# A change to a kernel

A Trainium2 kernel in raw Bass. Each change is traced through the code before it is run; then its result is given, and at the end why.

## The inputs

From the reference program:

~~~python
D_MODEL = 1024
BATCH = 1
SEQ = 256
DEPTH = 2
CONV_CH = 512
N_HEADS = 8
HEAD_DIM = 64
ATTN_CH = N_HEADS * HEAD_DIM
D_MIX = CONV_CH + ATTN_CH
D_IN = 2 * CONV_CH + 3 * ATTN_CH
CONV_K = 31
GRID_W = 64
WIN_R = 8
WIN_C = 16
Q_CB = 16
N_CB = GRID_W // Q_CB
BAND_C = Q_CB + WIN_C
D_FF = 2816
N_EXPERTS = 8
TOP_K = 2
D_FF_EXPERT = 3584
MOE_BLK = 128
N_DENSE = (DEPTH + 1) // 2
N_MOE = DEPTH // 2
D_PLE = 256
LN_EPS = 1e-5
DEEPNORM_ALPHA = (2.0 * DEPTH) ** 0.25
DEEPNORM_BETA = (8.0 * DEPTH) ** -0.25
CTX_LEN = 256
ATT_HEADS = 8
ATT_KV_HEADS = 2
ATT_HEAD_DIM = 64
ATT_WIDTH = ATT_HEADS * ATT_HEAD_DIM
KV_WIDTH = ATT_KV_HEADS * ATT_HEAD_DIM
WINDOW = 128
BLOCK = 128
ROPE_BASE = 10000.0
M_HEADS = 4
M_HEAD_DIM = 128
M_WIDTH = M_HEADS * M_HEAD_DIM
CONV_K_2 = 5
CHUNK = 128
N_DIR = 2
MIX_WIDTH = ATT_WIDTH + M_WIDTH
EPS = 1e-6
IN_COLS = 2 * ATT_WIDTH + 2 * KV_WIDTH + 5 * M_WIDTH + 2 * N_DIR * M_HEADS
_drawn_inputs = setup_inputs
def setup_inputs(seed=0):
    out = dict(first_inputs(seed))
    for name, value in second_inputs(seed + 1).items():
        if name != "x":
            out[name + "_2"] = value
    return out
def setup_inputs(seed=0):
    import zlib
    import numpy as np
    out = dict(_drawn_inputs(seed))
    spreads = {}
    factors = {'b_in': 4.811,
     'conv_b': 4.771,
     'conv_ln_g': 8.0,
     'conv_ln_b': 8.0,
     'rpb': 8.0,
     'ple_gate_b': 8.0,
     'b_ada_2': 5.401,
     'norm_g_2': 8.0,
     'conv_b_2': 176.654,
     'sink_2': 8.0,
     'head_g_2': 8.0,
     'final_g_2': 23.657}
    for name, (base, spread) in spreads.items():
        noise = np.random.default_rng([zlib.crc32(name.encode()), seed]).standard_normal(out[name].shape)
        drawn = base * np.exp(spread * noise) if base else spread * noise
        out[name] = __import__('jax').numpy.asarray(drawn.astype(out[name].dtype))
    for name, factor in factors.items():
        out[name] = (out[name] * factor).astype(out[name].dtype)
    return out
~~~

## The kernel

This version passes the check below. Parts that the changes do not touch are left out, as marked.

~~~python
from contextlib import ExitStack
import numpy as np
import concourse.bass as bass
from concourse import mybir
F32 = mybir.dt.float32
ALU = mybir.AluOpType
ACT = mybir.ActivationFunctionType
AX = mybir.AxisListType
P = 128
T = 256
TT = T // P
D = 1024
KC = D // P
DEPTH = 2
# ... lines 15 to 23 left out
D_FF = 2816
EXPERTS = 8
# ... lines 26 to 28 left out
ALPHA = (2.0 * DEPTH) ** 0.25
# ... lines 30 to 37 left out
GW = UC // KC
SLOTS = 6
MOE_SLOTS = 12
GROUPS_DENSE = D_FF // GW
GROUPS_EXPERT = D_FFE // GW
UNITS_IN = 10
UNITS_ADA = 3 * D // GW
UNITS_OUT = D // GW
# ... lines 46 to 59 stand in the diff
OUTS = [n for n in NORMS if not n.startswith("conv")]
def moe_order():
    for n in range(STEPS + 1):
        c, i = divmod(n, 3)
        if n < STEPS:
            for k in range(2):
                for r in (1 + n // GROUPS_EXPERT, 5 + n // GROUPS_EXPERT):
                    yield r, 3 * (n % GROUPS_EXPERT) + k
        if i == 0:
            if c:
                yield 4, 3 * (c - 1) + 2
            if c < CELLS:
                yield 0, 3 * c
                yield 0, 3 * c + 1
        elif i == 1:
            yield 4, 3 * c
            yield 4, 3 * c + 1
            yield 0, 3 * c + 2
# ... lines 78 to 83 stand in the diff
        if n < MOE_START:
            slot = n % SLOTS
        elif n < MOE_END:
            slot = (n - MOE_START) % MOE_SLOTS
        else:
            slot = (n - MOE_END) % SLOTS
        count, last = had.get(slot, (0, -1))
# ... lines 91 to 105 left out
def param_columns():
    c = Columns()
    c.add("ln_in_g", KC), c.add("ln_in_b", KC)
    for l in range(DEPTH):
        for name, n in (("b_a", CC), ("b_g", CC), ("b_q", CC), ("b_k", CC), ("conv_w", CC * CONV_K),
                        ("conv_b", CC), ("conv_ln_g", CC), ("conv_ln_b", CC), ("b_out", KC), ("ln1_g", KC),
                        ("ln1_b", KC), ("ple_gate_b", KC), ("ln2_g", KC), ("ln2_b", KC), ("b_v", CONV_CH),
# ... lines 113 to 127 left out
PC, CN = param_columns(), const_columns()
def build(nc, weights, params, consts, x_t, ctx_t, p_t, rel, out):
    with ExitStack() as ctx:
# ... lines 131 to 133 left out
        par = sb("par", [P, PC.n])
        con = sb("con", [P, CN.n])
        xc = sb("xc", [P, KC, 2 * T])
        small = sb("small", [P, 400])
        crowded = ctx.enter_context(nc.sbuf_tensor("crowded", [P, EXPERTS + 1], mybir.dt.int32))
# ... lines 139 to 141 left out
        def carver(space, limit):
            at = [0]
            def carve(*shape):
                n = int(np.prod(shape))
                v = space[:, at[0]:at[0] + n]
                at[0] += n
                assert at[0] <= limit, at[0]
                names = "abcd"[:len(shape)]
                if len(shape) > 1:
                    v = v.rearrange(f"p ({' '.join(names)}) -> p {' '.join(names)}",
                                    **{k: s for k, s in zip(names[1:], shape[1:])})
                return v
            return carve
        cut = carver(small, 400)
# ... lines 156 to 165 left out
        cut = carver(work, WORK)
        cen, sq = cut(KC, T), cut(KC, T)
        res, mix1, ple = cut(KC, T), cut(KC, T), cut(KC, T)
        h_tok = cut(TT, D)
# ... lines 170 to 173 left out
        p_sb = cut(DEPTH, 2, T)
        act_sb, silu_sb = cut(2, 2, T), cut(2, 2, T)
        cond_row = cut(2, T)
        std1, rstd1, sig_sb = cut(T), cut(T), cut(2, T)
# ... lines 178 to 181 left out
        def slot_view(slot):
            return ring[:, slot, :] if slot < SLOTS else extra[slot - SLOTS]
# ... lines 184 to 197 stand in the diff
        slot_of, gate, counts = by_expert[:, 0:2], by_expert[:, 2:4], by_expert[:, 5]
        cut = carver(work, WORK)
# ... lines 200 to 222 left out
        cut = carver(work[:, pre_at:pre_at + 8 * 2 * SEG2], 8 * 2 * SEG2)
        amask, decay = cut(8, P), cut(8, P)
        num, first_inter_s = cut(M_HEADS, M_DH + 1), cut(M_HEADS, M_DH + 1)
        cut = carver(work[:, aq_at:aq_at + 2560], 2560)
# ... lines 227 to 229 left out
        inter_s = (first_inter_s, last_inter_s)
        names = """weights_used inputs_loaded late_loaded rel_loaded rel_ready out_stored
# ... lines 232 to 238 stand in the diff
            first_silu first_weighted first_act first_added little_copied little_silu little_act little_added
            late_gates late_row late_row_out late_h late_silu late_weighted late_act late_down late_added
# ... lines 241 to 250 left out
        bank_full = [ctx.enter_context(nc.semaphore(f"bank_full{i}")) for i in range(8)]
# ... lines 252 to 257 left out
        def normk(name):
            return NORMS.index(name) + 1
        def chunks_of(name):
            return CC if name.startswith("conv") else KC
        def before(name):
            return sum(chunks_of(n) for n in NORMS[:NORMS.index(name)])
        def outk(name, chunk=KC - 1):
            return OUTS.index(name) * KC + chunk + 1
        def source(name, c):
            if name.startswith("ln1"):
                return s["mix_added"], KC * int(name[-1]) + c + 1
# ... lines 269 to 300 left out
        def _(eng):
# ... lines 302 to 304 left out
            release, held = [0], [0]
            def fill(key, bank, read_by):
                if readers[bank] is not None:
                    eng.wait_ge(*readers[bank])
                count[bank] += 1
                placed[key] = (bank, count[bank])
                readers[bank] = read_by
                return ps[:, bank, :]
# ... lines 313 to 320 left out
            def mm(o, lhs, rhs, start, stop, **kw):
                ins = eng.matmul(o, lhs, rhs, start=start, stop=stop, **kw)
                if release[0]:
                    ins.then_inc(s["weights_used"], int(release[0]))
                    release[0] = 0
                return ins
            def norm(name, src, chunks, n, centred=True, bank=0):
                k, base = normk(name), before(name)
# ... lines 329 to 337 left out
                for c in range(chunks):
                    eng.wait_ge(s["norm_squared"], base + c + 1)
                    last = mm(o[:, 0:n], ones, b[:, c, 0:n], c == 0, c == chunks - 1)
                last.then_inc(bank_full[bank + 1], 1)
            fresh = [None]
            def chunk_ready(c):
                if fresh[0] is not None:
                    eng.wait_ge(s["norm_out"], outk(fresh[0], c))
                    if fresh[0].startswith("rms"):
                        eng.wait_ge(s["norm_out_a"], KC * int(fresh[0][-1]) + c + 1)
                    if c == KC - 1:
                        fresh[0] = None
            def features(w, col, o, src, n, kc=KC, wide=GW):
                for c in range(kc):
                    if kc == KC:
                        chunk_ready(c)
                    last = mm(o, w[:, c * wide + col:c * wide + col + P], src[:, c, 0:n], c == 0, c == kc - 1)
                return last
# ... lines 356 to 360 left out
            def block1_projection(l):
                fresh[0] = "in" if l == 0 else "ln2_0"
                for j in range(CC):
# ... lines 364 to 366 left out
                    features(w, P, o[:, T:2 * T], xc, T).then_inc(bank_full[j % 4], 1)
                for j in range(CC):
# ... lines 369 to 371 left out
                    features(w, P, o[:, T:2 * T], xc, T).then_inc(bank_full[4 + j % 4], 1)
                for j in range(2):
# ... lines 374 to 376 left out
                    tokens(w, GW, o[:, T:2 * T], xc, 1).then_inc(bank_full[4 + j], 1)
# ... lines 378 to 430 left out
            def block1_out(l):
                eng.wait_ge(s["conv_mixed"], CC * (l + 1))
                eng.wait_ge(s["nbr_out"], CC * (l + 1))
                for c in range(KC):
# ... lines 435 to 437 left out
                    o = fill(("mix", l, c), b, (s["mix_biased"], KC * l + c + 1))
                    features(w, (c % 2) * P, o[:, 0:T], mix1, T).then_inc(bank_full[b], 1)
            def ple_products(l):
                eng.wait_ge(s["late_loaded"], 16 * N_LATE)
                w = next_unit()
                for c in range(KC):
                    if c % 2 == 0:
                        o = fill(("ple", l, c // 2), 2 + c // 2, (s["ple_copied"], 4 * l + c // 2 + 1))
# ... lines 446 to 453 stand in the diff
                    b = 4 + c % 4
                    o = fill(("pgate", l, c), b, (s["ple_gate"], KC * l + c + 1))
                    features(w, (c % 2) * P, o[:, 0:T], xc, T).then_inc(bank_full[b], 1)
            def router():
                o = fill(("logits",), 0, (s["logits_out"], 1))
                for t in range(TT):
                    for c in range(KC):
                        last = mm(o[:, t * 8:t * 8 + 8], xc[:, c, t * P:t * P + P],
                                  par[:, PC("w_router", c * EXPERTS, EXPERTS)], c == 0, c == KC - 1)
                last.then_inc(bank_full[0], 1)
            def places():
                eng.wait_ge(s["chosen_out"], 1)
                o = fill(("places",), 0, (s["places_out"], 1))
# ... lines 467 to 471 left out
            def turn_tokens():
                for t in range(TT):
                    for half in range(2):
                        b = 2 * t + half
                        o = fill(("htok", t, half), b, (s["h_turned"], b + 1))
                        for c in range(4):
                            last = eng.transpose(o[:, c * P:c * P + P], xc[:, 4 * half + c, t * P:t * P + P], ident)
                        last.then_inc(bank_full[b], 1)
            def moe():
                G = GROUPS_EXPERT
                order = moe_order()
                def take(rank, unit, beside=False):
                    assert next(order) == (rank, unit)
                    return next_unit(beside)
# ... lines 486 to 549 left out
                def first_down(c):
                    eng.wait_ge(s["first_act"], c + 1)
                    w = take(0, 3 * c + 2)
                    for part in range(4):
                        b = 5 + part % 2
                        o = fill(("first_y", c, part), b, (s["first_added"], 4 * c + part + 1))
                        for f in range(2):
                            for k in range(2):
                                at = k * D + (2 * part + f) * P
                                last = mm(o[:, f * T:f * T + T], w[:, at:at + P], act_sb[:, c % 2, k, :], k == 0, k == 1)
                        last.then_inc(bank_full[b], 1)
                def little_up(c):
                    o = fill(("little_h", c), 7, (s["little_copied"], c + 1))
                    for k in range(2):
                        w = take(4, 3 * c + k)
                        for f in range(KC):
                            q = f % 4
                            last = mm(o[COL * q:COL * q + COL, k * GW:(k + 1) * GW], xg[:, f, PAIRS * P:SEL],
# ... lines 568 to 576 left out
                def little_down(c):
                    eng.wait_ge(s["little_act"], c + 1)
                    w = take(4, 3 * c + 2)
                    o = fill(("little_y", c), 7, (s["little_added"], c + 1))
                    for q in range(4):
                        half, k = divmod(q, 2)
# ... lines 583 to 588 stand in the diff
                    final = pair == PAIRS - 1
                    for part in range(4):
                        b = (5, 6, 2, 3)[part] if final else 5 + part % 2
                        o = fill(("scatter", pair, part), b, (s["scattered"], 4 * pair + part + 1))
                        for f in range(2):
                            c = 2 * part + f
                            last = mm(o[:, f * T:f * T + T], y_sb[:, c * P:c * P + P], sel_t[:, pair, :], True, not final)
                            if final:
                                own = slice(64 * (c // 4), 64 * (c // 4) + 64)
                                last = mm(o[:, f * T:f * T + T], little_y[own, (c % 4) * P:(c % 4) * P + P],
                                          sel_t[own, PAIRS, :], False, True)
                        last.then_inc(bank_full[b], 1)
                gather()
                for n in range(STEPS + 1):
# ... lines 603 to 615 left out
                    else:
                        little_fold(c)
                        if c in (5, 9):
# ... lines 619 to 624 stand in the diff
                is_over = eng.value_load(crowded[0:1, EXPERTS:EXPERTS + 1], min_val=0, max_val=1)
                with eng.If(is_over != 0):
                    for r in readers:
                        eng.wait_ge(*r)
                    with eng.Fori(0, EXPERTS - 1) as it:
# ... lines 630 to 632 left out
                        for g in range(G):
                            for k in range(2):
                                eng.wait_ge(late_in[k], 16 * G * it + 16 * (g + 1))
                                for half in range(2):
                                    for c in range(KC):
                                        at = c * GW + half * P
                                        last = eng.matmul(ps[:, 4 + half, k * T:k * T + T], extra[k][:, at:at + P],
                                                          xc[:, c, 0:T], start=c == 0, stop=c == KC - 1)
# ... lines 641 to 645 left out
                            for k in range(2):
                                for f in range(KC):
                                    at = k * D + f * P
# ... lines 649 to 654 left out
            def ffn():
# ... lines 656 to 662 left out
                for g in range(GROUPS_DENSE + 1):
                    if g < GROUPS_DENSE:
# ... lines 665 to 671 left out
                        for c in range(2):
                            features(w, c * P, ps[:, b + c, T:2 * T], xc, T).then_inc(bank_full[b + c], 1)
# ... lines 674 to 688 left out
            def block2_first(l):
                n_q = 2 * T if l == 0 else T
                fresh[0] = f"rms{l}"
                for c in range(CC + 1):
# ... lines 693 to 696 left out
                    features(w, (c % 2) * P, o[:, 0:n], xn, n).then_inc(bank_full[c % 4], 1)
# ... lines 698 to 707 left out
                for c in range(CC):
# ... lines 709 to 711 left out
                    features(w, (c % 2) * P, o[:, 0:n_q], xn, n_q).then_inc(bank_full[c], 1)
# ... lines 713 to 928 left out
            def block2_out_start(l):
                eng.wait_ge(s["att_out"], CC * (l + 1))
                started = []
                for c in range(4):
                    if c % 2 == 0:
                        w = next_unit()
                        if c == 2:
                            release[0] = False
# ... lines 937 to 940 left out
            def block2_out(l, started):
                eng.wait_ge(s["mh_mixed"], 4 if l == 0 else 6)
                for c, (w, o) in enumerate(started):
                    if c == 2:
                        release[0] = True
# ... lines 946 to 953 left out
            norm("in", xc, KC, T)
            for l in range(DEPTH):
# ... lines 956 to 960 left out
                block1_attention(l, filler)
                for _ in filler:
# ... lines 963 to 977 stand in the diff
                norm(f"rms{l}", xc, KC, 2 * T, centred=False)
                block2_first(l)
# ... lines 980 to 984 left out
            norm("final", xc, KC, T, centred=False)
            assert unit_no[0] == UNITS, (unit_no[0], UNITS)
        def tile(eng, *key):
            b, n = placed[key]
            eng.wait_ge(bank_full[b], n)
            return ps[:, b, :]
        @block.sync
        def _(eng):
            eng.dma_start(con[:, 0:CN.early], consts[:, 0:CN.early]).then_inc(s["inputs_loaded"], 16)
            eng.dma_start(xc[:, :, 0:T], x_t).then_inc(s["inputs_loaded"], 16)
            eng.dma_start(par[:, :], params).then_inc(s["inputs_loaded"], 16)
            def load(n, unit):
                slot, _, before = RING[n]
                if before >= 0:
                    eng.wait_ge(s["weights_used"], before + 1)
                eng.dma_start(slot_view(slot), weights[unit]).then_inc(weights_in[slot], 16)
            for n in range(MOE_START):
                load(n, n)
            eng.wait_ge(s["order_out"], 1)
# ... lines 1004 to 1010 stand in the diff
            eng.dma_start(out, cen).then_inc(s["out_stored"], 16)
            eng.wait_ge(s["out_stored"], 16)
# ... lines 1013 to 1027 left out
        def _(eng):
            def norm(name, chunks, n, centred=True, src=None):
                k, base = normk(name), before(name)
                for c in range(chunks):
                    if centred:
                        eng.wait_ge(s["norm_centered"], base + c + 1)
# ... lines 1034 to 1040 left out
                eng.activation(o[:, 0:n], v[:, 0:n], ACT.Sqrt, bias=con[:, CN(eps)], scale=1.0 / (chunks * P))\
# ... lines 1042 to 1066 left out
            def conv_silu(l):
                for j in range(CC):
                    eng.wait_ge(s["norm_scaled"], before(f"conv{l}") + j + 1)
                    eng.activation(mix1[:, j, :], cen[:, j, :], ACT.Silu, bias=par[:, PC(f"conv_ln_b{l}", j)],
                                   scale=par[:, PC(f"conv_ln_g{l}", j)]).then_inc(s["conv_mixed"], 1)
            def block1_attention(l, filler):
                for i in range(HEADS + 4):
# ... lines 1074 to 1078 left out
                    if i < HEADS:
                        k = HEADS * l + i + 1
                        eng.wait_ge(s["nbr_max"], k)
                        for t in range(TT):
                            eng.activation(prob1[:, i % 3, t, :], prob1[:, i % 3, t, :], ACT.Exp,
                                           bias=rmax[:, i % 3, t:t + 1], accum_out=rsum[:, i % 3, t:t + 1])\
# ... lines 1085 to 1089 left out
            def block1_out(l):
                for c in range(KC):
                    o = tile(eng, "mix", l, c)
                    eng.activation(sq[:, c, :], o[:, 0:T], ACT.Identity, bias=par[:, PC(f"b_out{l}", c)])\
                        .then_inc(s["mix_biased"], 1)
            def ple_products(l):
                for c in range(4):
# ... lines 1097 to 1108 stand in the diff
            def tokens_copy():
                for t in range(TT):
                    for half in range(2):
                        o = tile(eng, "htok", t, half)
                        eng.activation(h_tok[:, t, half * 512:half * 512 + 512], o, ACT.Copy).then_inc(s["h_turned"], 1)
            def moe():
                G = GROUPS_EXPERT
# ... lines 1116 to 1122 stand in the diff
                        .then_inc(s["selt_out"], 1)
                o = tile(eng, "grow")
                eng.activation(gate_row, o[:, 0:T], ACT.Copy).then_inc(s["grow_out"], 1)
                for n in range(STEPS + 1):
# ... lines 1127 to 1142 left out
                        eng.activation(little_s.rearrange("p a b -> p (a b)"), o[:, 0:2 * COL], ACT.Silu)\
                            .then_inc(s["little_silu"], 1)
# ... lines 1145 to 1150 stand in the diff
                        base = eng.value_load(crowded[0:1, bass.ds(it + 1, 1)], min_val=0,
                                              max_val=(EXPERTS - 1) * MOE_UNITS)
                        eng.wait_ge(s["late_row"], it + 1)
                        eng.activation(gate_row, ps[:, 6, 0:T], ACT.Copy).then_inc(s["late_row_out"], 1)
                        for g in range(G):
                            eng.wait_ge(s["late_down"], G * it + (g + 1))
                            for k in range(3):
                                eng.dma_start(extra[k], weights[base + (MOE_START + 3 * g + k)]).then_inc(late_in[k], 16)
                            eng.wait_ge(s["late_h"], G * it + (g + 1))
                            eng.activation(silu_sb[:, 0], ps[:, 4:6, 0:T], ACT.Silu).then_inc(s["late_silu"], 1)
            def ffn():
                for g in range(GROUPS_DENSE):
# ... lines 1163 to 1166 left out
            def block2_first(l):
# ... lines 1168 to 1181 left out
                eng.activation(labs, labs, ACT.Ln, bias=con[:, CN("one")]).then_inc(s["lf_ln"], 1)
# ... lines 1183 to 1215 left out
            def block2_attention(l):
                items = att_pairs(l)
                for n in range(att_rounds(l)):
# ... lines 1219 to 1227 left out
                    if n < len(items):
# ... lines 1229 to 1232 left out
                        for half in range(2):
                            bias = rmax[:, k % 4, half:half + 1]
# ... lines 1235 to 1302 left out
            def mlstm_beside_projections(l):
# ... lines 1304 to 1314 left out
                eng.activation(mos[:, 0:q_tiles, :], mos[:, 0:q_tiles, :], ACT.Sigmoid).then_inc(s["mos_out"], 1)
# ... lines 1316 to 1318 left out
            def mlstm_std(l):
# ... lines 1320 to 1322 left out
                eng.activation(rms_i[:, 0:n], rms_s[:, 0:n], ACT.Sqrt, bias=con[:, CN("eps6")], scale=1.0 / M_DH)\
# ... lines 1324 to 1326 left out
            eng.dma_start(p_sb, p_t).then_inc(s["late_loaded"], 16)
            eng.dma_start(xc[:, :, T:2 * T], ctx_t).then_inc(s["late_loaded"], 16)
            eng.wait_ge(s["prep_done"], 1)
            eng.activation(cond_s[:, :, 0:2], par[:, PC.all("cond")].rearrange("p (c e) -> p c e", e=2), ACT.Silu)\
                .then_inc(s["cond_ready"], 1)
            norm("in", KC, T)
            for l in range(DEPTH):
# ... lines 1334 to 1339 left out
                block1_attention(l, filler)
                for _ in filler:
# ... lines 1342 to 1354 stand in the diff
                norm(f"rms{l}", KC, 2 * T, centred=False, src=xc)
                modulate(l)
# ... lines 1357 to 1360 left out
            norm("final", KC, T, centred=False, src=xc)
        @block.vector
        def _(eng):
# ... lines 1364 to 1371 left out
            def norm(name, src, chunks, n, gain, centred=True, dst=None):
                k, base = normk(name), before(name)
# ... lines 1374 to 1385 left out
                for c in range(chunks + 1):
# ... lines 1387 to 1389 left out
                    if c >= 1 and gain is not None:
                        eng.wait_ge(s["norm_scaled"], base + c)
# ... lines 1392 to 1426 left out
            def values(l):
                for j in range(2):
                    o = tile(eng, "v", l, j)
                    bias = rows(par[:, PC(f"b_v{l}", j * GW, GW)], TT)
                    eng.tensor_tensor(v1[:, :, j * GW:(j + 1) * GW], o.rearrange("p (a b) -> p a b", b=GW), bias,
                                      ALU.add).then_inc(s["v_out"], 1)
            def conditions(l):
                o = tile(eng, "mod", l)
                m = mod[:, l]
                bias = par[:, PC.all(f"b_ada{l}")].unsqueeze(2).broadcast_to([P, 3 * KC, 2])
# ... lines 1437 to 1459 left out
            def block1_out(l):
                for c in range(KC):
                    eng.wait_ge(s["mix_biased"], KC * l + c + 1)
                    eng.scalar_tensor_tensor(out=res[:, c, :], in0=xc[:, c, 0:T], scalar=ALPHA,
                                             in1=sq[:, c, :], op0=ALU.mult, op1=ALU.add).then_inc(s["mix_added"], 1)
                eng.wait_ge(s["mix_added"], KC * (l + 1))
            def routing():
                o = tile(eng, "logits")
                eng.tensor_copy(logits, o[:, 0:TT * 8].rearrange("p (a b) -> p a b", b=8))\
                    .then_inc(s["logits_out"], 1)
                eng.wait_ge(s["logits_out"], 1)
                link(eng.tensor_reduce(gmax[:, :, 0], logits, AX.X, ALU.max))
                eng.tensor_tensor(gexp, logits, gmax[:, :, 0:1].broadcast_to([P, TT, 8]), ALU.subtract)\
                    .then_inc(s["gate_exp"], 1)
# ... lines 1474 to 1484 left out
                eng.tensor_scalar(rank_t, rank_t, float(TOP_K), None, ALU.is_lt).then_inc(s["chosen_out"], 1)
                eng.wait_ge(s["chosen_out"], 1)
                eng.wait_ge(s["gate_exp"], 2)
# ... lines 1488 to 1491 left out
            def places():
# ... lines 1493 to 1496 left out
                eng.tensor_copy(counts, o[:, 16:24]).then_inc(s["places_out"], 1)
                eng.wait_ge(s["dve_order"], order[0])
                eng.wait_ge(s["places_out"], 1)
                link(eng.tensor_scalar(slot_of, slot_of, -1.0, None, ALU.add))
            def by_tokens():
# ... lines 1502 to 1515 left out
                eng.tensor_copy(crowded[:, 0:EXPERTS], by_rank[:, 4]).then_inc(s["order_out"], 1)
            def choose():
                iota = con[:, CN.all("slot")]
                for t in range(TT):
# ... lines 1520 to 1523 left out
                    eng.tensor_tensor(pairs[:, :, BIG:P], rows(iota[:, 0:LITTLE], PAIRS),
                                      own[:, 5:8].broadcast_to([P, PAIRS, LITTLE]), ALU.is_equal)
                    ins = eng.tensor_tensor(sel[:, t, PAIRS * P:SEL], iota[:, 0:LITTLE],
# ... lines 1527 to 1529 left out
                for t in range(TT):
                    pairs, pairs_g = (v[:, t, 0:PAIRS * P].rearrange("p (a b) -> p a b", b=P) for v in (sel, sel_g))
                    own = by_rank[:, 2 + t].unsqueeze(2)
                    eng.tensor_tensor(pairs_g[:, :, 0:BIG], pairs[:, :, 0:BIG],
                                      own[:, 1:4].broadcast_to([P, PAIRS, BIG]), ALU.mult)
                    eng.tensor_tensor(pairs_g[:, :, BIG:P], pairs[:, :, BIG:P],
                                      own[:, 5:8].broadcast_to([P, PAIRS, LITTLE]), ALU.mult)
                    eng.tensor_tensor(sel_g[:, t, PAIRS * P:].rearrange("p (a b) -> p a b", b=LITTLE),
                                      rows(sel[:, t, PAIRS * P:SEL], 4),
                                      by_rank[:, 2 + t, 4:5].unsqueeze(2).broadcast_to([P, 4, LITTLE]), ALU.mult)
                gates = by_rank[:, 2:4, 0:1]
                eng.tensor_tensor(gate_diag, rows(ident, TT), gates.broadcast_to([P, TT, P]), ALU.mult)\
                    .then_inc(s["moe_sel_g"], 1)
            def leftovers():
# ... lines 1544 to 1546 left out
                eng.tensor_scalar(crowded[:, EXPERTS:EXPERTS + 1], over_any, 0.5, None, ALU.is_gt)\
                    .then_inc(s["crowded_out"], 1)
                link(eng.tensor_tensor(late_gate, by_rank[:, 0:2], rows(capacity, TT), ALU.is_ge))
                link(eng.tensor_tensor(late_gate, late_gate, by_rank[:, 2:4], ALU.mult))
            def moe():
                G = GROUPS_EXPERT
                def add(o, b):
                    r = res[:, 2 * b:2 * b + 2, :]
                    return eng.tensor_tensor(r, o.rearrange("p (a b) -> p a b", b=T), r, ALU.add)
# ... lines 1556 to 1564 stand in the diff
                    if n < STEPS:
                        o = tile(eng, "pair_h", n)
                        eng.wait_ge(s["pair_silu"], n + 1)
                        eng.tensor_tensor(pair_a[:, n % 2, :], pair_s[:, n % 2, :], o[:, GW:2 * GW], ALU.mult)\
                            .then_inc(s["pair_act"], 1)
                    if i == 0:
# ... lines 1571 to 1578 left out
                        if c < CELLS:
                            v = silu_sb[:, c % 2]
                            eng.wait_ge(s["first_silu"], c + 1)
                            eng.tensor_tensor(v, v, rows(gate_row, 2), ALU.mult).then_inc(s["first_weighted"], 1)
                            o = tile(eng, "first_h", c, 1)
                            eng.wait_ge(s["first_weighted"], c + 1)
# ... lines 1585 to 1590 stand in the diff
                            o = tile(eng, "first_y", c, part)
                            if c:
                                eng.wait_ge(s["first_added"], 4 * (c - 1) + part + 1)
                            add(o, part).then_inc(s["first_added"], 1)
                    else:
# ... lines 1596 to 1600 left out
                        if c in (5, 9):
                            eng.wait_ge(s["first_added"], 4 * (c + 1))
                            scatter(c // 4 - 1)
# ... lines 1604 to 1609 stand in the diff
                is_over = eng.value_load(crowded[0:1, EXPERTS:EXPERTS + 1], min_val=0, max_val=1)
                with eng.If(is_over != 0):
                    eng.sem_inc(s["late_down"], 1)
                    eng.sem_inc(s["late_added"], 4)
                    with eng.Fori(0, EXPERTS - 1) as it:
                        eng.tensor_tensor(gate_diag, rows(ident, TT),
                                          late_gate[:, :, bass.ds(it + 1, 1)].broadcast_to([P, TT, P]), ALU.mult)\
# ... lines 1617 to 1629 left out
            def ple_products(l):
                eng.wait_ge(s["ple_copied"], 4 * (l + 1))
                for c in range(KC):
                    eng.wait_ge(s["ple_gate"], KC * l + c + 1)
                    eng.tensor_tensor(ple[:, c, :], ple[:, c, :], sig_sb[:, c % 2, :], ALU.mult)\
                        .then_inc(s["ple_out"], 1)
                eng.wait_ge(s["ple_out"], KC * (l + 1))
                ins = eng.scalar_tensor_tensor(out=res, in0=xc[:, :, 0:T], scalar=ALPHA, in1=ple,
                                               op0=ALU.mult, op1=ALU.add)
                ins.then_inc(s["res_ready"], 1)
                eng.wait_ge(s["res_ready"], l + 1)
# ... lines 1641 to 1669 left out
            def gates2(l):
                for t in range(4):
# ... lines 1672 to 1675 left out
                    eng.tensor_tensor(gf[:, t, :], o[:, P + 8:P + 16], par[:, gb[1]], ALU.add).then_inc(s["vg_out"], 1)
# ... lines 1677 to 1898 left out
            def block2_out(l):
                for c in range(KC):
                    o = tile(eng, "xo", l, c)
                    for e in range(2 if l == 0 else 1):
                        v = xc[:, c, e * T:(e + 1) * T]
# ... lines 1904 to 1909 left out
            for l in range(DEPTH):
                eng.tensor_scalar(bq_s[:, l, :], par[:, PC.all(f"b_q{l}")], DH ** -0.5, None, ALU.mult)
                eng.tensor_scalar(nsink[:, l, :], par[:, PC.all(f"sink{l}")], -1.0, None, ALU.mult)
# ... lines 1913 to 1916 left out
            norm("in", xc, KC, T, layer_gain("ln_in_g", "ln_in_b", xc))
            for l in range(DEPTH):
# ... lines 1919 to 1925 left out
                norm(f"ln1_{l}", res, KC, T, layer_gain(f"ln1_g{l}", f"ln1_b{l}", xc))
                if l == 1:
                    routing()
                    places()
# ... lines 1930 to 1939 stand in the diff
            prepare_block2()
            for l in range(DEPTH):
                coefficients(l)
                zero_margins()
                norm(f"rms{l}", xc, KC, 2 * T, modulate(l), centred=False)
# ... lines 1945 to 1951 left out
            norm("final", xc, KC, T,
                 lambda c, a: eng.tensor_scalar(cen[:, c, :], cen[:, c, :], par[:, PC("final_g", c)], None, ALU.mult),
                 centred=False, dst=cen)
def weight_units(a):
# ... lines 1956 to 1963 left out
    def whole(w):
        for c in range(0, w.shape[1], GW):
            columns(w, [(c, c + GW)])
# ... lines 1967 to 1974 left out
    for l in range(DEPTH):
# ... lines 1976 to 1981 left out
        for j in range(2):
            columns(w, [(q0 + 1024 + j * GW, q0 + 1024 + (j + 1) * GW)])
# ... lines 1984 to 1991 stand in the diff
                for g in range(0, D_FFE, GW):
# ... lines 1993 to 1998 stand in the diff
    def pairs(base, i):
        return [(base + i * DH, base + i * DH + DH), (base + (i + 4) * DH, base + (i + 4) * DH + DH)]
    for l in range(DEPTH):
# ... lines 2002 to 2016 left out
        whole(np.concatenate(rows, axis=0))
    assert n[0] == UNITS
    return units
def param_tile(a):
    t = np.zeros((P, PC.n), np.float32)
    def col(name, v):
        t[:, PC.all(name)] = v.reshape(-1, P).T
    def row(name, v):
        t[:, PC.all(name)] = v.reshape(1, -1)
# ... lines 2026 to 2111 left out
~~~

## The check

Each version is built for the chip and then run in the instruction-level simulator with its race detector on. The run must end, and the outputs must be finite and agree with the reference within bounds. A version can fail by a data race, a semaphore race, a deadlock, NaN or inf, wrong values, a read of memory that it has not written, or a refusal by the build. The simulator fills memory that was never written with NaN and refuses most reads of bytes that still belong to an earlier tile.

## Change 1, to the kernel above

~~~diff
--- before.py
+++ after.py
@@ -46,14 +46,16 @@
 UNITS_IN2 = ["aq", "aq", "ak", "vg", "az", "az", "mk", "mk", "mq", "mq", "mv", "mv", "mz", "mz", "mo", "mo"]
 CHUNKS2 = [4, 5, 6, 7, 0, 1, 2, 3]
 UNITS_BEFORE_FFN = UNITS_IN + UNITS_ADA + UNITS_OUT + 1 + UNITS_OUT
-MOE_START = 2 * UNITS_BEFORE_FFN + 3 * GROUPS_DENSE
+MOE_START = 2 * UNITS_BEFORE_FFN - UNITS_OUT + 3 * GROUPS_DENSE
 MOE_UNITS = 3 * GROUPS_EXPERT
 BIG, LITTLE, COL = 96, 32, 32
 PAIRS = 3
 SEL = PAIRS * (BIG + LITTLE) + LITTLE
 STEPS = PAIRS * GROUPS_EXPERT
 CELLS = GROUPS_EXPERT
-MOE_END = MOE_START + EXPERTS * MOE_UNITS
+MOE_END = MOE_START + EXPERTS * MOE_UNITS + UNITS_OUT
+GATE_CELLS = [3, 5, 7, 9]
+GATES = -1
 UNITS = MOE_END + DEPTH * (len(UNITS_IN2) + UNITS_OUT)
 assert STEPS == 3 * CELLS
 NORMS = ["in", "conv0", "ln1_0", "ln2_0", "conv1", "ln1_1", "ln2_1", "rms0", "rms1", "final"]
@@ -78,6 +80,8 @@
         if n:
             for r in (1 + (n - 1) // GROUPS_EXPERT, 5 + (n - 1) // GROUPS_EXPERT):
                 yield r, 3 * ((n - 1) % GROUPS_EXPERT) + 2
+        if i == 0 and c in GATE_CELLS:
+            yield GATES, GATE_CELLS.index(c)
 def ring_places():
     places, had = [], {}
     for n in range(UNITS):
@@ -184,14 +188,14 @@
         cut = carver(relb.rearrange("p a b c -> p (a b c)"), TT * HEADS * T)
         xg, little_y = cut(KC, SEL), cut(512)
         little_s, little_at = cut(2, COL), cut(2, COL)
-        cut = carver(ple.rearrange("p a b -> p (a b)"), KC * T)
-        sel_t, y_sb = cut(PAIRS + 1, T), cut(D)
+        y_sb = p_sb.rearrange("p a b c -> p (a b c)")
         cut = carver(h_tok.rearrange("p a b -> p (a b)"), TT * D)
         pair_s, pair_a, pair_at, little_part = cut(2, GW), cut(2, GW), cut(2, GW), cut(512)
         cut = carver(work[:, GLU + 2 * UC:PROB - TT * HEADS * T], 1144)
         sel, gate_row = cut(TT, SEL), cut(T)
         cut = carver(work[:, TAIL:], WORK - TAIL)
         sel_g, gate_diag = cut(TT, (PAIRS + 1) * P), cut(TT, P)
+        sel_t = sel_g.rearrange("p a b -> p (a b)").rearrange("p (a b) -> p a b", b=T)
         by_expert, by_rank, spread = cut(6, EXPERTS), cut(6, EXPERTS), cut(6, EXPERTS, EXPERTS)
         place_of, one_hot, over, late_gate = cut(EXPERTS), cut(EXPERTS, EXPERTS), cut(EXPERTS), cut(TT, EXPERTS)
         over_any = cut(1)
@@ -232,7 +236,7 @@
             norm_src norm_centered norm_squared norm_std norm_scaled norm_out norm_out_a coef_out
             cond_ready cond_row prep_done glu_gate glu_out qk_out v_out mod_out conv_mixed
             nbr_scored nbr_max nbr_exp nbr_prob nbr_turned nbr_out
-            mix_biased mix_added ple_copied ple_gate ple_out logits_out gate_exp chosen_out places_out
+            mix_biased mix_added ple_copied ple_gate ple_out ple_added logits_out gate_exp chosen_out places_out
             crowded_out h_turned ffn_silu ffn_act res_added
             order_out res_ready moe_sel moe_sel_g xg_a xg_d selt_out grow_out
             pair_silu pair_act pair_at_out pair_y_a pair_y_d scattered
@@ -446,8 +450,8 @@
                     last = features(w, c * P, o[:, (c % 2) * T:(c % 2) * T + T], p_sb[:, l], T, kc=2, wide=D)
                     if c % 2:
                         last.then_inc(bank_full[2 + c // 2], 1)
-                if l == 0:
-                    fresh[0] = "ln1_0"
+            def ple_gates(l):
+                fresh[0] = "ln1_0"
                 for c in range(KC):
                     if c % 2 == 0:
                         w = next_unit()
@@ -583,6 +587,12 @@
                         at = k * D + half * 512
                         last = mm(o[COL * q:COL * q + COL, :], little_at[:, k, :], w[:, at:at + 512], True, True)
                     last.then_inc(bank_full[7], 1)
+                def gates(j):
+                    w = take(GATES, j)
+                    o = fill(("late_gate", j), 7, (s["ple_gate"], KC + 2 * j + 2))
+                    for f in range(2):
+                        last = features(w, f * P, o[:, f * T:f * T + T], xc, T)
+                    last.then_inc(bank_full[7], 1)
                 def scatter(pair):
                     eng.wait_ge(s["pair_y_a"], pair + 1)
                     eng.wait_ge(s["pair_y_d"], pair + 1)
@@ -619,6 +629,8 @@
                             scatter(c // 4 - 1)
                     if n:
                         pair_down(n - 1)
+                    if i == 0 and c in GATE_CELLS:
+                        gates(GATE_CELLS.index(c))
                 eng.wait_ge(s["little_added"], CELLS)
                 scatter(PAIRS - 1)
                 assert next(order, None) is None
@@ -963,15 +975,15 @@
                     pass
                 block1_out(l)
                 norm(f"ln1_{l}", res, KC, T)
+                ple_products(l)
                 if l == 1:
                     eng.wait_ge(s["norm_out"], outk(f"ln1_{l}"))
                     router()
                     turn_tokens()
                     places()
-                ple_products(l)
-                if l == 1:
                     moe()
                 else:
+                    ple_gates(l)
                     ffn()
                 norm(f"ln2_{l}", res, KC, T)
             for l in range(DEPTH):
@@ -1004,7 +1016,10 @@
             base = [eng.value_load(crowded[0:1, r:r + 1], min_val=0, max_val=(EXPERTS - 1) * MOE_UNITS)
                     for r in range(EXPERTS)]
             for m, (rank, unit) in enumerate(moe_order()):
-                load(MOE_START + m, base[rank] + (MOE_START + unit))
+                if rank == GATES:
+                    load(MOE_START + m, MOE_END - UNITS_OUT + unit)
+                else:
+                    load(MOE_START + m, base[rank] + (MOE_START + unit))
             for n in range(MOE_END, UNITS):
                 load(n, n)
             eng.wait_ge(s["norm_out"], outk("final"))
@@ -1097,12 +1112,14 @@
                     o = tile(eng, "ple", l, c)
                     eng.activation(ple[:, 2 * c:2 * c + 2, :].rearrange("p a b -> p (a b)"), o, ACT.Copy)\
                         .then_inc(s["ple_copied"], 1)
+            def ple_gate(l, c, o):
+                if KC * l + c >= 2:
+                    eng.wait_ge(s["ple_out"], KC * l + c - 1)
+                eng.activation(sig_sb[:, c % 2, :], o, ACT.Sigmoid, bias=par[:, PC(f"ple_gate_b{l}", c)])\
+                    .then_inc(s["ple_gate"], 1)
+            def ple_gates(l):
                 for c in range(KC):
-                    o = tile(eng, "pgate", l, c)
-                    if KC * l + c >= 2:
-                        eng.wait_ge(s["ple_out"], KC * l + c - 1)
-                    eng.activation(sig_sb[:, c % 2, :], o[:, 0:T], ACT.Sigmoid,
-                                   bias=par[:, PC(f"ple_gate_b{l}", c)]).then_inc(s["ple_gate"], 1)
+                    ple_gate(l, c, tile(eng, "pgate", l, c)[:, 0:T])
             def gate_exp():
                 eng.wait_ge(s["gate_exp"], 1)
                 eng.activation(gexp, gexp, ACT.Exp).then_inc(s["gate_exp"], 1)
@@ -1116,7 +1133,7 @@
                 for c in range(0, KC, 2):
                     o = tile(eng, "xg", c)
                     eng.activation(xg[:, c, :], o[:, 0:SEL], ACT.Copy).then_inc(s["xg_a"], 1)
-                eng.wait_ge(s["res_ready"], 2)
+                tile(eng, "selt", 1)
                 for b in range(2):
                     o = tile(eng, "selt", b)
                     eng.activation(sel_t[:, 2 * b:2 * b + 2, :].rearrange("p a b -> p (a b)"), o, ACT.Copy)\
@@ -1145,6 +1162,11 @@
                     if n and n % G == 0:
                         o = tile(eng, "pair_y", n // G - 1, 0)
                         eng.activation(y_sb[:, 0:512], o, ACT.Copy).then_inc(s["pair_y_a"], 1)
+                    if i == 0 and c in GATE_CELLS:
+                        j = GATE_CELLS.index(c)
+                        o = tile(eng, "late_gate", j)
+                        for f in range(2):
+                            ple_gate(1, 2 * j + f, o[:, f * T:f * T + T])
                 is_over = eng.value_load(crowded[0:1, EXPERTS:EXPERTS + 1], min_val=0, max_val=1)
                 with eng.If(is_over != 0):
                     with eng.Fori(0, EXPERTS - 1) as it:
@@ -1342,13 +1364,13 @@
                     pass
                 block1_out(l)
                 norm(f"ln1_{l}", KC, T)
+                ple_products(l)
                 if l == 1:
                     gate_exp()
                     tokens_copy()
-                ple_products(l)
-                if l == 1:
                     moe()
                 else:
+                    ple_gates(l)
                     ffn()
                 norm(f"ln2_{l}", KC, T)
             for l in range(DEPTH):
@@ -1556,9 +1578,24 @@
                 def scatter(pair):
                     for part in range(4):
                         add(tile(eng, "scatter", pair, part), part).then_inc(s["scattered"], 1)
+                def gates(j):
+                    c = 2 * j
+                    eng.wait_ge(s["ple_copied"], 8)
+                    for f in range(2):
+                        eng.wait_ge(s["ple_gate"], KC + c + f + 1)
+                        eng.tensor_tensor(ple[:, c + f, :], ple[:, c + f, :], sig_sb[:, f, :], ALU.mult)\
+                            .then_inc(s["ple_out"], 1)
+                    eng.wait_ge(s["first_added"], 4 * GATE_CELLS[j])
+                    if GATE_CELLS[j] == 6:
+                        eng.wait_ge(s["scattered"], 4)
+                    eng.wait_ge(s["ple_out"], KC + c + 2)
+                    eng.tensor_tensor(res[:, c:c + 2, :], res[:, c:c + 2, :], ple[:, c:c + 2, :], ALU.add)\
+                        .then_inc(s["ple_added"], 1)
                 for c in range(1, KC, 2):
                     o = tile(eng, "xg", c)
                     eng.tensor_copy(xg[:, c, :], o[:, 0:SEL]).then_inc(s["xg_d"], 1)
+                eng.tensor_scalar(res, xc[:, :, 0:T], ALPHA, None, ALU.mult).then_inc(s["res_ready"], 1)
+                eng.wait_ge(s["res_ready"], 2)
                 eng.wait_ge(s["grow_out"], 1)
                 for n in range(STEPS + 1):
                     c, i = divmod(n, 3)
@@ -1585,6 +1622,8 @@
                             eng.tensor_tensor(act_sb[:, c % 2], v, o.rearrange("p (a b) -> p a b", b=T), ALU.mult)\
                                 .then_inc(s["first_act"], 1)
                     elif i == 1:
+                        if c in GATE_CELLS:
+                            eng.wait_ge(s["ple_added"], GATE_CELLS.index(c) + 1)
                         if c in (6, 10):
                             eng.wait_ge(s["scattered"], 4 * (c // 4))
                         for part in range(4):
@@ -1604,6 +1643,8 @@
                     if n and n % G == 0:
                         o = tile(eng, "pair_y", n // G - 1, 1)
                         eng.tensor_copy(y_sb[:, 512:1024], o).then_inc(s["pair_y_d"], 1)
+                    if i == 0 and c in GATE_CELLS:
+                        gates(GATE_CELLS.index(c))
                 eng.wait_ge(s["first_added"], 4 * CELLS)
                 scatter(PAIRS - 1)
                 eng.wait_ge(s["scattered"], 4 * PAIRS)
@@ -1930,10 +1971,9 @@
                     by_tokens()
                     choose()
                     leftovers()
-                ple_products(l)
-                if l == 1:
                     moe()
                 else:
+                    ple_products(l)
                     ffn()
                 norm(f"ln2_{l}", res, KC, T, layer_gain(f"ln2_g{l}", f"ln2_b{l}", xc))
             eng.wait_ge(s["norm_out"], outk("ln2_1"))
@@ -1984,8 +2024,8 @@
         whole(a["w_ada_2"][l])
         whole(a["w_out"][l])
         put(a["ple_w"][l], None)
-        whole(a["ple_gate_w"][l])
         if l == 0:
+            whole(a["ple_gate_w"][l])
             ffn(a["ffn_w1"][0], a["ffn_w3"][0], a["ffn_w2"][0])
         else:
             for e in range(EXPERTS):
@@ -1993,6 +2033,7 @@
                     columns(a["moe_w1"][0, e], [(g, g + GW)])
                     columns(a["moe_w3"][0, e], [(g, g + GW)])
                     put(a["moe_w2"][0, e][g:g + GW], None)
+            whole(a["ple_gate_w"][l])
     A = 512
     at = dict(aq=0, ak=A, av=A + 128, az=A + 256, mq=2 * A + 256, mk=3 * A + 256, mv=4 * A + 256, mo=5 * A + 256,
               mz=6 * A + 256, mi=7 * A + 256, mf=7 * A + 264)
~~~

### Trace

1. The diff in order.
- Constants: `MOE_START` loses `UNITS_OUT`, `MOE_END` gains it; `GATE_CELLS = [3, 5, 7, 9]`, rank `GATES = -1`.
- `moe_order` yields four gate units at i == 0 of those cells.
- Buffers: `y_sb` moves onto `p_sb`, `sel_t` onto `sel_g`; `ple` is no longer shared. New semaphore `ple_added`.
- Tensor: `ple_gates` is split from `ple_products`; `gates(j)` in bank 7; `ple_products(1)` moves before the router.
- Sync: gate units load from `MOE_END - UNITS_OUT + unit`.
- Scalar: `ple_gate` helper, `tile(eng, "selt", 1)` replaces the `res_ready` wait, late gates in the loop.
- Vector: `gates(j)`, `res = ALPHA * xc`, a `ple_added` wait.
- `weight_units`: layer 1's `ple_gate_w` goes after the experts.

2. Unit numbers. GW is 256 (`UNITS_OUT = D // GW` matches four gate units; two columns of GW make the 512 of `b_v`). `UNITS_ADA` = 12, `UNITS_OUT` = 4, `GROUPS_DENSE` = 11, `GROUPS_EXPERT` = 14. `UNITS_BEFORE_FFN` = 10 + 12 + 4 + 1 + 4 = 31. `MOE_START` = 62 - 4 + 33 = 91, formerly 95. `MOE_END` = 91 + 336 + 4 = 431. Experts lie at 91..426 and gates at 427..430, which is `MOE_END - UNITS_OUT + unit`. The weights are found at the right addresses, the `base + (MOE_START + 3 * g + k)` of the overflow branch included.

3. Order of takes. Tensor runs `pair_down(n - 1)` and then `gates` at i == 0; `moe_order` yields the down pair and then the gate. The `take` assertion holds for n = 9, 15, 21, 27.

4. `sel_t` over `sel_g`: both are 1024 words. Could scalar overwrite `sel_g` while tensor still reads it for tile 1? `tile(eng, "selt", 1)` waits for the second tile first, and the Trainium skill's TensorE page says matmuls complete in program order. The banks of the two selt tiles are in omitted lines, so whether they share one is not settled here.

5. `y_sb` over `p_sb`: 2·2·256 = 1024 = D. The last reads are the matmuls of `ple_products(1)`, before the router; the copies into `y_sb` wait for `pair_y` tiles, much later on the same in-order queue.

6. `ple`, `sig_sb`. For l = 1, c = 0 scalar waits `ple_out` ≥ 7, which covers the read of `sig_sb[:, 0]` by layer 0's c = 6. For j = 1, f = 0 (c = 2) it waits 9, incremented in vector's `gates(0)`. Vector waits `ple_gate` KC + c + f + 1, and `(2j + f) % 2` is f. Consistent.

7. Bank 7. `gates` fills after `little_down`, and its reader is `("ple_gate", KC + 2j + 2)`, i.e. both halves. The f = 1 group starts after f = 0 has finished accumulating, so clearing the written-bits costs no data.

8. `res`. `tensor_scalar(res, xc…)` is a legal single-source op, followed by `wait_ge(s["res_ready"], 2)`. At cell 3 the gate waits `first_added` ≥ 12, and cell 3's adds wait `ple_added` ≥ 1. At cell 5 the gate (n = 15) precedes scatter 0 (n = 17), which waits `first_added` ≥ 24. Cell 6 waits `scattered` ≥ 4, and the gate of cell 7 waits `first_added` ≥ 28, hence after scatter 0. Cell 9's gate precedes scatter 1 likewise. The test `GATE_CELLS[j] == 6` is never true and is not needed. The chain on `res` closes.

9. The ring, since `MOE_START` moved. Below 91 the slot is n % 6; from 91 it is (n - 91) % 12. Unit 90, the last one before the experts, is layer 1's `ple_w` (`put(a["ple_w"][l], None)` is followed directly by the expert units). 90 % 6 = 0, so it lies in slot 0. Unit 91 has slot (91 - 91) % 12 = 0 as well. `RING[91]` therefore has `before` = 90, and sync's `load` executes `eng.wait_ge(s["weights_used"], before + 1)`, that is ≥ 91.

10. Who makes `weights_used` reach 91? The visible increment is in `mm`: `if release[0]: ins.then_inc(s["weights_used"], int(release[0]))`, then `release[0] = 0`. The body of `next_unit` is omitted, but `block2_out_start` shows its sense: after `w = next_unit()` at c == 2 it sets `release[0] = False`, and `block2_out` sets it True at c == 2, when the first unit is finished with. So `next_unit` arms a release of the previous unit, carried by the first matmul after it. `release, held = [0], [0]` starts with nothing held, so the first unit releases nothing.

11. Counting: the first matmul of unit 90, inside `ple_products(1)`, brings the count to 90 (units 0..89). The 91st release rides on the first matmul after `next_unit` for unit 91. Could another matmul carry it earlier? Router, `places` and `gather` may go through `mm`, but `release[0]` was cleared by unit 90's first matmul and no printed line rearms it there. Before that 91st release, `next_unit` must have waited for `weights_in[0]` from unit 91, since the matmul reads it.

12. So sync waits at unit 91 for `weights_used` ≥ 91, and tensor waits at unit 91's arrival for `weights_in[0]`. Each needs the other. Sync's later loads sit behind the blocked wait. In the old layout `MOE_START` was 95, its last earlier unit 94 lay in slot 94 % 6 = 4, and unit 95 in slot 0 followed unit 90, already released by the gate units; no cycle existed.

13. The other boundary: 340 units end in slot 339 % 12 = 3, and unit 431 goes to slot 0, last held by unit 427 (offset 336). No neighbour shares a slot there, so that boundary closes.

14. Weighing: data placement, gate arithmetic and `res` ordering close. The slot collision of units 90 and 91 is reached on every schedule, at the first expert unit. The remaining doubt is the unseen body of `next_unit`. The forecast is a deadlock between sync's `weights_used` wait and tensor's `weights_in[0]` wait.

Verdict before the run: it deadlocks (chance of passing: 12 in 100).

### Result

The version deadlocked.

~~~text
DeadlockException: Deadlock detected!
simulate(): machine quiescent with 17 timeline(s) still parked — deadlock:
  core 0 I-13756: parked on SemWait { wait: SyncWait { sync_type: semaphore, id: 233, ant_name: Some("bank_full2"), wait_mode: sem_ge_imm, wait_value: Some(23), wait_reg: None }, receive_overhead_ns: 8 }
  core 0 I-16235: parked on SemWait { wait: SyncWait { sync_type: semaphore, id: 233, ant_name: Some("bank_full2"), wait_mode: sem_ge_imm, wait_value: Some(23), wait_reg: None }, receive_overhead_ns: 11 }
  core 0 I-18326: parked on SemWait { wait: SyncWait { sync_type: semaphore, id: 96, ant_name: Some("barrier_Pool_Activation_PE_DVE_SP_gather"), wait_mode: sem_ge_imm, wait_value: Some(4), wait_reg: None }, receive_overhead_ns: 8 }
[cut]
~~~

## Trying a fix

Step 12's cycle fits: two parked timelines want fill 23 of bank 2 (`bank_full2`), likely the first `pair_h`, read by scalar and vector. Tensor never supplies it. A repair must give unit 91 another slot than unit 90's; continuing the rotation does so.

~~~diff
--- before.py
+++ after.py
@@ -89,5 +89,5 @@
             slot = n % SLOTS
         elif n < MOE_END:
-            slot = (n - MOE_START) % MOE_SLOTS
+            slot = (n - MOE_START + MOE_START % SLOTS) % MOE_SLOTS
         else:
             slot = (n - MOE_END) % SLOTS
~~~

Unit 91 takes slot 1, last held by 85; 92 to 95 follow 86 to 89, and 102 is the first to reuse slot 0 after 90. At the end unit 431 follows 426, so no neighbours share a slot. Slots 6 to 11 may now fill before tensor's first expert matmul, though still after `order_out`; buffers under `extra` are left out, so a race there is the main risk, besides faults the deadlock hid. Chance of passing: 80 in 100.

The patched version passed the check.

The run confirms that taking unit 91 out of unit 90's slot ends the deadlock; the patched version was not run on a chip. It cures the fault, adds no wait and keeps the whole change. Another slot was not the only possible repair: a release of unit 90 issued before the tensor queue waits for unit 91 would break the cycle too. The feared race over `extra` did not show. That the parked readers wanted `pair_h` stays a guess at left-out lines, and the printed part of the message shows neither wait of step 12's cycle. `(n - MOE_END) % SLOTS` restarts the numbering too: it is safe with these counts, but another count would need the same test.

## Why change 1 failed

A unit's load may wait only for a release that the tensor queue issues before it waits for that unit. The rule follows from sync's `eng.wait_ge(s["weights_used"], before + 1)` and from `release[0]`: by the reading of steps 10 and 11, unit 90's release rides on the first `mm` after `next_unit` for unit 91. Before the change the four gate units, 91 to 94, stood between units 90 and 95 of slot 0, so the release came in time.

A chip would hang too: the Trainium skill's page on debugging hangs lists unsatisfiable semaphore waits as a cause. Not run there.

The trace in hindsight. The forecast before the run, a deadlock, was right. Steps 9 to 12 decided it, and they hold. Steps 10 and 11 rested on the left-out body of `next_unit`; the pass of the patched version, which changes only the slot numbers, supports their reading. Step 4's doubt over the banks of the selt tiles raised no complaint in the patched version, which keeps that code. No second fault showed.

To carry over. When a change moves, adds or removes units of a ring, recompute the slots, above all on both sides of a boundary where the numbering restarts. For each unit and the one that held its slot before, check that the earlier one's release is issued before the queue waits for the later one; adjacent units in one slot are the first to suspect.
